# A change to a kernel

A Trainium2 kernel in raw Bass. Each change is traced through the code before it is run; then its result is given, and at the end why.

## The inputs

From the reference program:

~~~python
D_MODEL = 1024
BATCH = 1
SEQ = 256
DEPTH = 2
EPS = 1e-6
HEAD_DIM = 64
Q_BLOCK = 128
LRU_WIDTH = 512
LRU_BLOCKS = 8
LRU_BLOCK = LRU_WIDTH // LRU_BLOCKS
CONV_WIDTH = 4
LRU_C = 8.0
NSA_HEADS = 8
NSA_KV_GROUPS = 2
NSA_HPG = NSA_HEADS // NSA_KV_GROUPS
CMP_LEN = 32
CMP_STRIDE = 16
CMP_HIDDEN = 128
SLC_LEN = 64
SLC_TOPN = 8
WIN = 512
FORCE_SCORE = 1e4
DSA_HEADS = 16
DSA_KV_HEADS = 2
DSA_HPG = DSA_HEADS // DSA_KV_HEADS
IDX_HEADS = 8
IDX_DIM = 64
IDX_TOPK_MAX = 256
D_FF = -(-8 * D_MODEL // (3 * 256)) * 256
NSA_Q = NSA_HEADS * HEAD_DIM
NSA_KV = NSA_KV_GROUPS * HEAD_DIM
IN0_SIZES = (LRU_WIDTH, LRU_WIDTH, NSA_Q, NSA_KV, NSA_KV, NSA_KV, NSA_KV, NSA_KV, NSA_KV, NSA_HEADS * 3)
IN0 = sum(IN0_SIZES)
MIX0 = LRU_WIDTH + NSA_Q
IN1_SIZES = (DSA_HEADS * HEAD_DIM, DSA_KV_HEADS * HEAD_DIM, DSA_KV_HEADS * HEAD_DIM, IDX_HEADS * IDX_DIM, IDX_DIM, IDX_HEADS)
IN1 = sum(IN1_SIZES)
MIX1 = DSA_HEADS * HEAD_DIM
CTX_LEN = 256
GRID_W = 64
SGU_HEADS = 4
def setup_inputs(seed=0):
    out = dict(first_inputs(seed))
    for name, value in second_inputs(seed + 1).items():
        if name != "x":
            out[name + "_2"] = value
    return out
def setup_inputs(seed=0):
    import zlib
    import numpy as np
    out = dict(_drawn_inputs(seed))
    spreads = {}
    factors = {'l0_norm_mix': 3.662,
     'l0_norm_ffn': 3.116,
     'l0_mod_b': 3.351,
     'l0_conv_b': 5.316,
     'l0_lru_ba': 8.0,
     'l0_lru_bx': 8.0,
     'l0_cmp_pe_k': 6.521,
     'l0_cmp_w1_k': 2.673,
     'l1_norm_mix': 3.104,
     'l1_norm_ffn': 3.239,
     'l1_mod_b': 3.961,
     'ctx_2': 3.563,
     'b_ada_2': 4.067,
     'sgu_norm_2': 8.0,
     'b_sgu_2': 8.0,
     'q_lora_norm_2': 8.0,
     'kv_lora_norm_2': 8.0,
     'q_norm_2': 8.0,
     'k_norm_2': 8.0}
    for name, (base, spread) in spreads.items():
        noise = np.random.default_rng([zlib.crc32(name.encode()), seed]).standard_normal(out[name].shape)
        drawn = base * np.exp(spread * noise) if base else spread * noise
        out[name] = __import__('jax').numpy.asarray(drawn.astype(out[name].dtype))
    for name, factor in factors.items():
        out[name] = (out[name] * factor).astype(out[name].dtype)
    return out
~~~

## The kernel

This version passes the check below. Parts that the changes do not touch are left out, as marked.

~~~python
from contextlib import ExitStack
import numpy as np
import concourse.bass as bass
from concourse import mybir
F32 = mybir.dt.float32
ACT = mybir.ActivationFunctionType
ALU = mybir.AluOpType
X = mybir.AxisListType.X
P = 128
D = 1024
DC = D // P
T = 256
NT = T // P
F = 2816
FC = F // P
EPS = 1e-6
HD = 64
# ... lines 18 to 22 left out
CMP_LEN, CMP_STRIDE = 32, 16
# ... lines 24 to 27 left out
GE = P // CAP
# ... lines 29 to 55 left out
def ada(matrix, first=0, end=12):
    return [("ada", matrix, s) for s in range(first, end)]
ADA_AT = {
# ... lines 59 to 96 left out
    for layer in range(2):
# ... lines 98 to 106 left out
def program(nc, A):
    ctx = ExitStack()
    with ctx:
        def sb(name, cols):
            return ctx.enter_context(nc.sbuf_tensor(name, [P, cols], F32))
        def sem(name):
            return ctx.enter_context(nc.semaphore(name))
# ... lines 114 to 116 left out
        hT_ = sb("hT", DC * T)
        tab = sb("tab", C_ROPE - C_CAUSAL)
        ones = sb("ones", P)
# ... lines 120 to 124 left out
        small = sb("small", 232)
# ... lines 126 to 128 left out
        banks = [ctx.enter_context(nc.psum_tensor(f"bank{i}", [P, 512], F32)) for i in range(8)]
# ... lines 130 to 132 left out
        xT, cT, hT = v3(xT_, 0, DC, T), v3(cT_, 0, DC, T), v3(hT_, 0, DC, T)
# ... lines 134 to 148 left out
        MODO = [0, 48, 96, 192]
        def mod(matrix, seg, c, n=1, cond=0):
            if matrix < 2:
                o = MODO[matrix] + seg * 8 + c
                return mods[:, o:o + n]
            o = MODO[matrix] + (seg * 8 + c) * 2 + cond
            return mods[:, o:o + 2 * n - 1:2] if n > 1 else mods[:, o:o + 1]
# ... lines 156 to 159 left out
        for k, key in enumerate(pieces):
# ... lines 161 to 166 left out
        slot_of, before, landed, count = [], [], [], [0] * MOE_SLOTS
        freed = [-1] * SLOTS + [None] * (MOE_SLOTS - SLOTS)
        for k, key in enumerate(pieces):
# ... lines 170 to 183 left out
        slot_loaded = [sem(f"slot_loaded{i}") for i in range(MOE_SLOTS)]
        slots_released = sem("slots_released")
        loads, early_loads = sem("loads"), sem("early_loads")
        tab_loaded, x_loaded, ctx_loaded = sem("tab_loaded"), sem("x_loaded"), sem("ctx_loaded")
        row_loads = sem("row_loads")
        out_copied, stored = sem("out_copied"), sem("stored")
        pe_to_dve, dve_read = sem("pe_to_dve"), sem("dve_read")
        pe_to_act, act_read = sem("pe_to_act"), sem("act_read")
        pe_phase, act_phase, dve_phase = sem("pe_phase"), sem("act_phase"), sem("dve_phase")
        dve_chain, act_chain = sem("dve_chain"), sem("act_chain")
        dve_made_for_pe, act_made_for_pe = sem("dve_made_for_pe"), sem("act_made_for_pe")
# ... lines 195 to 202 stand in the diff
        ada_product_done = sem("ada_product_done")
        gu_ready, silu_ready, act_ready = sem("gate_up_ready"), sem("silu_ready"), sem("act_ready")
        acc_ready = sem("acc_ready")
        scores_ready, negmax_ready, exp_done = sem("scores_ready"), sem("negmax_ready"), sem("exp_done")
        probs_ready, turned, turned_copied = sem("probs_ready"), sem("turned"), sem("turned_copied")
        index_added = sem("index_added")
        gathered, xs_ready = sem("gathered"), sem("xs_ready")
        gu_done, hid_silu, hid_ready = sem("gu_done"), sem("hid_silu"), sem("hid_ready")
        hid_turned, hid_copied, y_ready, y_read = sem("hid_turned"), sem("hid_copied"), sem("y_ready"), sem("y_read")
        weights_ready, weights_turned = sem("weights_ready"), sem("weights_turned")
        spread_done, spread_added = sem("spread_done"), sem("spread_added")
# ... lines 214 to 272 left out
        yT = v3(scr, 0, DC, T)
# ... lines 274 to 276 left out
        actT = af.take(4, T)
# ... lines 278 to 320 left out
        xs = [ax.take(DC, P) for _ in range(2)]
# ... lines 322 to 334 left out
        def source(key):
# ... lines 336 to 358 left out
            if kind == "out":
                layer, half = key[1:]
# ... lines 361 to 403 left out
        def _(sp):
            sp.dma_start(tab[:, :], A["shape_tables"][:, C_CAUSAL:C_ROPE]).then_inc(tab_loaded, 16)
            sp.dma_start(tok_in[:, :, :], A["x"][0].rearrange("(t p) d -> p t d", p=P)).then_inc(x_loaded, 16)
            def load_small():
                o = 0
                for n in VEC_NAMES[2]:
                    sp.dma_start(vec_rows[o:o + VEC_ROWS[n], 2, :], vector_rows(n)).then_inc(loads, 16)
# ... lines 411 to 416 left out
                for i, n in enumerate(("l0_cmp_pe_k", "l0_cmp_pe_v")):
                    for j in range(2):
                        sp.dma_start(pe_rows[:, i * P + j * HD:i * P + j * HD + HD], A[n]).then_inc(loads, 16)
# ... lines 420 to 437 left out
            def load_ada(layer, first, end):
                pieces_ = ada_beside_ffn(layer)
                before = len(ada_ops[0]) if layer else 0
                for i in range(first, min(end, len(pieces_))):
                    if i == 0:
                        sp.wait_ge(slots_released, index[("out", layer, 0)][0] + 1)
                    if i >= ADA_SLOTS:
                        sp.wait_ge(ada_product_done,
# ... lines 446 to 449 left out
                    sp.dma_start(ada_slots[at % ADA_SLOTS], src).then_inc(ada_slot_loaded[at % ADA_SLOTS], 16)
            k = 0
            while k < len(pieces):
                key = pieces[k]
                if before[k] >= 0:
                    sp.wait_ge(slots_released, before[k] + 1)
                for (p0, p1), (o, n), src in source(key):
                    dst = slot(k)[p0:p1, o:o + n]
                    if len(src.shape) == 3:
                        dst = dst.rearrange("p (a b) -> p a b", a=src.shape[1])
                    sp.dma_start(dst, src).then_inc(slot_loaded[slot_of[k]], 16)
                if k in ada_at:
                    load_ada(*ada_at[k])
                k += 1
# ... lines 464 to 470 stand in the diff
                if key == ("mla", 0) \
                        and ("mla", 0) not in pieces[:k - 1]:
                    sp.wait_ge(ada_cols, ada_total)
                    for l in range(2):
                        sp.dma_start(v3(wrt, l * P, DC, NE),
# ... lines 476 to 478 left out
                if key == ("mla", 1) and pieces[k - 3][0] == "moe":
                    sp.wait_ge(slots_released, k - 2)
                    load_rows(1)
            sp.wait_ge(out_copied, DC // 2)
            sp.dma_start(A["out"][0].rearrange("(t p) d -> p t d", p=P), tok_in[:, :, :]).then_inc(stored, 16)
            sp.wait_ge(stored, 16)
# ... lines 485 to 490 stand in the diff
            return [(qt, cp, g) for qt in range(NT) for cp in range(4) for g in range(2)]
        def mla_units():
            return [(qt, h) for qt in range(NT) for h in range(MH)]
# ... lines 494 to 500 stand in the diff
            def mm(out, lhsT, rhs, start=True, stop=True, signal=None):
                ins = nc.tensor.matmul(out, lhsT, rhs, start=start, stop=stop, skip_group_check=True)
                if signal is not None:
                    ins.then_inc(signal, 1)
                elif owed:
                    owed.pop(0)
                    ins.then_inc(slots_released, 1)
                return ins
# ... lines 509 to 519 left out
            def from_dve():
                n["from_dve"] += 1
                pe.wait_ge(dve_made_for_pe, n["from_dve"])
            def from_act():
                n["from_act"] += 1
                pe.wait_ge(act_made_for_pe, n["from_act"])
            def bank_for_dve():
                k = n["dve"]
                n["dve"] += 1
                if k >= 2:
                    pe.wait_ge(dve_read, k - 1)
                return banks[k % 2]
            def bank_for_act():
                k = n["act"]
                n["act"] += 1
                if k >= 2:
                    pe.wait_ge(act_read, k - 1)
                if n["turned"] > n["columns_read"]:
                    pe.wait_ge(ada_read, n["turned"])
                    n["columns_read"] = n["turned"]
                return banks[2 + k % 2]
            def use(key):
                k = n["piece"]
                assert pieces[k] == key, (pieces[k], key)
                n["piece"] += 1
                pe.wait_ge(slot_loaded[slot_of[k]], landed[k])
                return slot(k)
            def release():
                owed.append(1)
            def settle():
# ... lines 550 to 577 stand in the diff
                k = n["ada"] - 1
                matrix, s = ada_log[-1]
                lo, m = (0, 1) if matrix < 2 else (1, 2)
                pe.wait_ge(ada_copied, k + 1)
# ... lines 582 to 586 left out
            def ada_pieces(keys, turn_last=True):
                for key in keys:
                    w = use(key).rearrange("p (c n) -> p c n", c=DC)
                    k = n["ada"]
                    if k >= 1:
                        pe.wait_ge(ada_copied, k)
                    if n["act"] > n["jobs_read"]:
                        pe.wait_ge(act_read, n["act"])
                        n["jobs_read"] = n["act"]
                    for c in range(DC):
                        j = c % 4
                        mm(banks[2][32 * j:32 * j + 32, :], csil[:, c, :], w[:, c, :], start=(c < 4),
                           stop=(c >= 4), signal=ada_rows if c == DC - 1 else None)
                    release()
                    if n["ada"] > n["turned"]:
                        ada_columns()
                        n["turned"] += 1
                    n["ada"] += 1
                    ada_log.append(key[1:])
                if turn_last and n["ada"] > n["turned"]:
                    ada_columns()
                    n["turned"] += 1
            def ada_sum(products):
# ... lines 610 to 613 left out
                if n["act"] > n["jobs_read"]:
                    pe.wait_ge(act_read, n["act"])
# ... lines 616 to 620 left out
            def ada_turn():
                k = n["ada"] - 1
                pe.wait_ge(ada_copied, k + 1)
                pe.wait_ge(ada_read, k)
                for j in range(4):
# ... lines 626 to 655 stand in the diff
                for s in range(steps):
                    nf = min(4, FC - 4 * s)
                    wg = use(("wg", layer, s))[:, 0:DC * nf * P].rearrange("p (c n) -> p c n", c=DC)
                    wu = use(("wu", layer, s))[:, 0:DC * nf * P].rearrange("p (c n) -> p c n", c=DC)
                    for k in range(nf):
                        f = 4 * s + k
                        b = banks[(f_base + f) % 2]
                        if f >= 2:
                            pe.wait_ge(act_ready, f_base + f - 1)
# ... lines 665 to 672 stand in the diff
                            mm(b[:, T:2 * T], wu[:, c, k * P:(k + 1) * P], hT[:, c, :],
                               start=(c == 0), stop=(c == DC - 1),
                               signal=gu_ready if c == DC - 1 else None)
                        if k > 0:
                            if k == 1:
                                wd = use(("wd", layer, s))[:, 0:nf * D].rearrange("p (c n) -> p c n", c=nf)
                            down(f - 1, wd, k - 1, False)
                        if f - 1 in done:
                            ada_sum(before + 32 * (done[f - 1] + 1))
                        if f - 2 in done:
                            ada_turn()
                    release()
                    release()
                    down(4 * s + nf - 1, wd, nf - 1, True)
                n["gu"] += FC
                settle()
# ... lines 689 to 720 left out
            b = bank_for_dve()
            for t in range(2):
                rows = sum(VEC_ROWS[m] for m in VEC_NAMES[t])
                turn(b[:, t * P:t * P + rows], vec_rows[0:rows, t, :], pe_to_dve if t else None)
            pe.wait_ge(x_loaded, 16)
# ... lines 726 to 734 stand in the diff
            for i in range(2):
# ... lines 736 to 743 stand in the diff
            release()
            w = use(("in0", 0)).rearrange("p (c n) -> p c n", c=DC)
            for m in range(LC):
                b = bank_for_act()
                to_T(b[:, 0:T], w, m * P, P, signal=pe_to_act)
            release()
            w = use(("in0", 2)).rearrange("p (c n) -> p c n", c=DC)
# ... lines 751 to 835 left out
            def V(i, ptu):
# ... lines 837 to 844 left out
                for s, vt in enumerate((vs0, vw0)):
                    for k in range(nb):
                        last = s == 1 and k == nb - 1
                        mm(o, vt[:, k, lo:lo + HD], ptu[:, (s * nb + k) * P:(s * nb + k + 1) * P],
                           start=False, stop=last, signal=pe_to_dve if last and g else None)
# ... lines 850 to 863 stand in the diff
                to_T_halves(b[:, 0:T], wq, (m * HD, m * HD), pe_to_act if m % 2 else pe_to_dve)
            release()
            release()
            w = use(("in1", 2)).rearrange("p (c n) -> p c n", c=DC)
            w3 = use(("in1", 3))[:, 0:DC * 328].rearrange("p (c n) -> p c n", c=DC)
            b = bank_for_act()
            to_T(b[:, 0:T], w, 0, P, signal=pe_to_act)
# ... lines 871 to 910 left out
            def V1(i, ptu):
# ... lines 912 to 916 left out
                for s in range(2):
                    for k in range(nb):
                        last = k == nb - 1
                        mm(b[lo:lo + HD, s * P:(s + 1) * P], v1[:, k, lo:lo + HD],
                           ptu[:, (s * nb + k) * P:(s * nb + k + 1) * P], start=(k == 0), stop=last,
# ... lines 922 to 937 stand in the diff
                        to_T(banks[4][:, c * T:(c + 1) * T], w, 256 + c * P, P)
                w2 = use(("in2", layer, 2))[:, 0:DC * 192].rearrange("p (c n) -> p c n", c=DC)
                to_T_halves(banks[5][:, T:2 * T], (w2, w2), (P, P))
                to_T(banks[5][:, 0:T], w2, 0, P, signal=pe_made_for_act)
                if full_:
                    b = bank_for_dve()
# ... lines 944 to 1068 left out
                from_dve()
                release()
                release()
                attention(len(units2), S2, V2, lambda i: nk // P, pt2, pr2)
                mixed()
                out_proj([("out2", layer, 0), ("out2", layer, 1)], yT)
# ... lines 1075 to 1082 stand in the diff
                for t in range(NT):
                    to_tok(b[:, t * NE:(t + 1) * NE], wr, 0, NE, t, h=mhT, signal=pe_to_dve if t else None)
                def turn_tokens(t):
                    for half in range(2):
                        b = bank_for_act()
# ... lines 1088 to 1103 left out
            def experts(layer, streams):
# ... lines 1105 to 1148 left out
                for g in range(NG):
                    pe.wait_ge(xs_ready, n["xs"])
                    for kind in range(2):
                        for s4 in range(4):
                            w = use(("moe", layer, kind, g, s4)).rearrange("p (e s n) -> p e s n", e=GE, s=2)
                            for c2 in range(2):
                                c = 2 * s4 + c2
                                for i, s in enumerate(streams):
                                    for j in range(GE):
                                        last = c2 == 1 and i == ns - 1 and j == GE - 1
# ... lines 1159 to 1176 left out
                    for f in range(4):
                        w = use(("moe", layer, 2, g, f)).rearrange("p (e n) -> p e n", e=GE)
                        for i, s in enumerate(streams):
                            if f == 0:
                                pe.wait_ge(hid_copied, halves_ + g * ns + i + 1)
                            for half in range(2):
                                for j in range(GE):
                                    last = half == 1 and i == ns - 1 and j == GE - 1
# ... lines 1185 to 1203 left out
        def _(act):
# ... lines 1205 to 1211 left out
            def link(ins):
                n["chain"] += 1
                ins.then_inc(act_chain, 1)
                act.wait_ge(act_chain, n["chain"])
            def job():
                k = n["act"]
                n["act"] += 1
                act.wait_ge(pe_to_act, k + 1)
                return banks[2 + k % 2]
            def from_dve():
                n["from_dve"] += 1
                act.wait_ge(dve_made_for_act, n["from_dve"])
# ... lines 1224 to 1239 stand in the diff
                    act.wait_ge(xn_ready, n["xn"])
                    nc.scalar.activation(dst[:, c, :], xn_[:, c, :], ACT.Identity, bias=B(c),
                                         scale=scale(c) if scale else 1.0).then_inc(h_ready, 1)
            def norm(src, dst, xn_, B, std_, sq, chunks=True, scale=None):
                norm_sums(src, std_, sq, chunks)
                if B:
                    norm_shift(dst, xn_, B, scale)
            def ada_pieces(count):
                for _ in range(count):
                    k = n["ada"]
                    n["ada"] += 1
                    act.wait_ge(ada_rows, k + 1)
                    if k >= 2:
                        act.wait_ge(ada_cols, k - 1)
                    nc.scalar.copy(brow[:, (k % 2) * 512:(k % 2 + 1) * 512], banks[2][:, :])\
                        .then_inc(ada_copied, 1)
            def ffn(layer):
                done = ada_group_done(layer)
                preload(ACT.Silu)
                for f in range(FC):
                    k = n["gu"]
                    n["gu"] += 1
                    act.wait_ge(gu_ready, k + 1)
                    if f >= 2:
                        act.wait_ge(act_ready, k - 1)
                    nc.scalar.activation(sil[:, k % 2, :], banks[k % 2][:, 0:T], ACT.Silu)\
                        .then_inc(silu_ready, 1)
                    if f - 1 in done:
                        ada_pieces(1)
            def attention(N, segs, pr_, pt_, scale, nb_of, sums, negs, fill=0):
# ... lines 1270 to 1272 left out
                for i in range(N + 2):
                    if i >= 2:
                        u = u0 + i - 2
                        nb = nb_of(i - 2)
                        act.wait_ge(turned, u + 1)
                        nc.scalar.copy(pt_[:, u % 2, 0:nb * P], banks[6 + u % 2][:, 0:nb * P])\
                            .then_inc(turned_copied, 1)
                    if i < N:
# ... lines 1281 to 1284 left out
                        for s in range(segs):
                            ins = nc.scalar.activation(
                                pr_[:, u % 2, s * nk:(s + 1) * nk], banks[4 + u % 2][:, s * nk:(s + 1) * nk],
                                ACT.Exp, bias=negs[:, (u % 2) * 2 + s:(u % 2) * 2 + s + 1],
                                scale=scale_of(i),
# ... lines 1290 to 1387 left out
            def mixers(layer, stream):
                full_ = stream == 1 or layer == 0
                src = xT if stream else cT
                cond = 0 if stream else 1
# ... lines 1392 to 1403 left out
                nc.scalar.activation(lrs, lrs, ACT.Sqrt).then_inc(act_made_for_dve, 1)
                ms = small[:, 112:114]
                if full_:
                    b = job()
                    nc.scalar.activation(uT, b[:, :].rearrange("p (c t) -> p c t", c=2),
                                         ACT.Gelu_apprx_tanh).then_inc(act_read, 1)
                    b = job()
                    nc.scalar.activation(vg, b[:, :].rearrange("p (c t) -> p c t", c=2),
                                         ACT.Gelu_apprx_tanh).then_inc(act_read, 1)
                    act.wait_ge(act_read, n["act"])
# ... lines 1414 to 1418 left out
                for g in range(2):
                    b = banks[6 + g][:, :].rearrange("p (c t) -> p c t", c=2)
                    nc.scalar.activation(ksq[:, g], b, ACT.Square)
                    nc.scalar.activation(kTn[:, g::2, T * stream:T * stream + T], b, ACT.Identity,
                                         scale=vec("k_nope", layer))
                act.drain().then_inc(act_made_for_pe, 1)
                for t in range(NT):
                    b = job()
                    nc.scalar.copy(vv[:, 2 * stream + t, :], b[:, :]).then_inc(act_read, 1)
                if full_:
# ... lines 1429 to 1436 left out
                    nc.scalar.activation(qraw if stream else qTr, b, ACT.Identity,
                                         scale=vec("q_rope", layer)).then_inc(act_read, 1)
# ... lines 1439 to 1442 left out
                nc.scalar.activation(rk, rk, ACT.Sqrt)
                act.drain().then_inc(act_made_for_dve, 1)
                if full_:
                    from_dve()
                    nc.scalar.activation(rqs, rqs, ACT.Sqrt).then_inc(act_made_for_dve, 1)
                    units2 = mla_units()
# ... lines 1449 to 1454 stand in the diff
                from_dve()
                norm(src, mhT, mxn, lambda c: mod(2 + layer, 3, c, 1, cond), mstd, mhT, False)
                from_dve()
                scores = small[:, 128:160] if stream == 0 else small[:, 200:232]
                nc.scalar.activation(scores, scores, ACT.Exp).then_inc(act_made_for_dve, 1)
                for t in range(NT):
                    for half in range(2):
                        b = job()
                        nc.scalar.copy(xtok[stream][:, t, half * 512:(half + 1) * 512], b[:, :]).then_inc(act_read, 1)
# ... lines 1464 to 1507 left out
        def _(dve):
# ... lines 1509 to 1516 left out
            def link(ins):
                n["chain"] += 1
                ins.then_inc(dve_chain, 1)
                dve.wait_ge(dve_chain, n["chain"])
            def job():
                k = n["dve"]
                n["dve"] += 1
                dve.wait_ge(pe_to_dve, k + 1)
                return banks[k % 2]
            def from_act():
                n["from_act"] += 1
                dve.wait_ge(act_made_for_dve, n["from_act"])
            tt, ts_, stt = nc.vector.tensor_tensor, nc.vector.tensor_scalar, nc.vector.scalar_tensor_tensor
# ... lines 1530 to 1542 stand in the diff
                        ins = tt(xn_[:, c, :], src[:, c, :], std_, ALU.mult)
                    else:
                        ins = stt(xn_[:, c, :], src[:, c, :], A_(c), std_, ALU.mult, ALU.mult)
                    if dst is not None:
                        ins.then_inc(xn_ready, 1)
# ... lines 1548 to 1562 stand in the diff
                    dve.wait_ge(ada_cols, n["ada"])
                    if matrix < 2:
                        src, dst = banks[3][:, 0:4], mods[:, MODO[matrix] + 4 * s:MODO[matrix] + 4 * s + 4]
                        bias = vec(f"l{matrix}_mod_b", 4 * s, 4)
                    else:
                        src = banks[3][:, 0:8].rearrange("p (a b) -> p a b", b=2)
                        o = MODO[matrix] + 8 * s
                        dst = mods[:, o:o + 8].rearrange("p (a b) -> p a b", b=2)
                        bias = bc(vec("b_ada_2", (matrix - 2) * 48 + 4 * s, 4), 2, [P, 4, 2])
                    tt(dst, src, bias, ALU.add).then_inc(ada_read, 1)
                dve.wait_ge(ada_read, n["ada"])
# ... lines 1574 to 1578 left out
            def ada_batch(layer, first, end):
                for k in range(first, end):
                    i, matrix, s, cond, row, c = ada_ops[layer][k]
# ... lines 1582 to 1587 left out
                    acc = ada_acc[:, group % 2, row % 4, :]
# ... lines 1589 to 1597 left out
            def ada_group(layer, g):
                n["ada"] += 1
                dve.wait_ge(ada_cols, n["ada"])
                turned = banks[3][:, :].rearrange("p (j r) -> p j r", j=4)
                for _, matrix, s, cond, row, c in ada_ops[layer][32 * g:32 * g + 32]:
                    if c < DC - 1:
                        continue
                    if matrix < 2:
                        dst = mods[:, MODO[matrix] + 4 * s:MODO[matrix] + 4 * s + 4]
                        bias = vec(f"l{matrix}_mod_b", 4 * s, 4)
                    else:
                        dst = mods[:, MODO[matrix] + 8 * s + cond:MODO[matrix] + 8 * s + cond + 7:2]
                        bias = vec("b_ada_2", (matrix - 2) * 48 + 4 * s, 4)
                    ins = tt(dst, turned[:, :, 32 * (row % 4)], bias, ALU.add)
                ins.then_inc(ada_read, 1)
            def ffn(layer):
                done, upto = ada_group_done(layer), ada_upto(layer)
                n["ada_first"] = n["ada"]
                for f in range(FC):
                    k = n["gu"]
                    n["gu"] += 1
                    dve.wait_ge(silu_ready, k + 1)
                    tt(actT[:, f % 4, :], sil[:, k % 2, :], banks[k % 2][:, T:2 * T], ALU.mult)\
                        .then_inc(act_ready, 1)
                    ada_batch(layer, upto[f - 1] if f else 0, upto[f])
                    if f - 2 in done:
                        ada_group(layer, done[f - 2])
                n["groups"] += len(done)
                dve.wait_ge(ada_read, n["ada"])
            def attention(N, segs, pr_, scale, nb_of, sums, negs, gate, V, every, fill=()):
                u0 = n["unit"]
                rs = small[:, 94:98]
                for i in range(N + 3):
                    if i < N:
# ... lines 1632 to 1638 left out
                        if callable(scale):
                            ts_(ng, ng, scale(i), None, ALU.mult).then_inc(negmax_ready, 1)
                        else:
                            ts_(ng, ng, FLOOR, -scale, ALU.max, ALU.mult).then_inc(negmax_ready, 1)
# ... lines 1643 to 1664 left out
            negs, sums = small[:, 84:88], small[:, 88:92]
            rqs, neg_rqs = small[:, 120:128], small[:, 100:108]
            nc.vector.memset(halves[0:HD, 0:32], 1.0)
            nc.vector.memset(halves[0:HD, 32:64], 0.0)
            nc.vector.memset(halves[HD:P, 0:32], 0.0)
# ... lines 1670 to 1675 stand in the diff
            dve.drain().then_inc(dve_made_for_pe, 1)
            b = job()
            for t in range(2):
                rows = sum(VEC_ROWS[m] for m in VEC_NAMES[t])
                ins = nc.vector.tensor_copy(vecs[:, t * P:t * P + rows], b[:, t * P:t * P + rows])
            ins.then_inc(dve_read, 1)
            dve.drain().then_inc(dve_made_for_act, 1)
            for c in range(0, DC, 2):
                b = job()
                nc.vector.tensor_copy(xT[:, c:c + 2, :], b[:, :].rearrange("p (a b) -> p a b", a=2))\
                    .then_inc(dve_read, 1)
# ... lines 1687 to 1694 left out
            nc.vector.tensor_copy(peT, b[:, 384:448]).then_inc(dve_read, 1)
            dve.drain().then_inc(dve_made_for_act, 1)
            link(nc.vector.memset(axp[:, :, 0:3], 0.0))
            for m in range(LC):
                b = job()
                nc.vector.tensor_copy(axp[:, m, 3:], b[:, 0:T]).then_inc(dve_read, 1)
                dve.wait_ge(dve_read, n["dve"])
# ... lines 1702 to 1724 left out
            ts_(s_, s_, -8.0, None, ALU.mult).then_inc(dve_made_for_act, 1)
            for kv in range(2):
                b = job()
                src = b[:, :].rearrange("p (g b l) -> p g l b", g=2, l=CMP_STRIDE)
# ... lines 1729 to 1814 left out
            for t in range(NT):
# ... lines 1816 to 1832 left out
                src = idx[:, t, 0:nk]
                wk = work[:, t, 0:nk]
                for r in range(TOPK // 8):
                    link(nc.vector.max(m8, src))
                    link(nc.vector.match_replace(wk, m8, src, TAKEN))
                    src = wk
# ... lines 1839 to 1852 left out
            def mixers(layer, stream):
                full_ = stream == 1 or layer == 0
                src = xT if stream else cT
                cond = 0 if stream else 1
# ... lines 1857 to 1900 left out
                if full_:
# ... lines 1902 to 1905 left out
                    for c in range(2):
                        b = job()
                        nc.vector.tensor_copy(acs[:, :, c, :], b[:, :].rearrange("p (s n) -> p s n", s=2))\
                            .then_inc(dve_read, 1)
                from_act()
                nc.vector.reciprocal(rk, rk).then_inc(dve_made_for_pe, 1)
                if full_:
# ... lines 1913 to 1918 left out
                    nc.vector.tensor_copy(rqs.rearrange("p (t h) -> p t h", t=NT),
                                          b[:, 0:T].rearrange("p (t h r) -> p t h r", t=NT, h=MH)[:, :, :, 0])\
                        .then_inc(dve_read, 1)
                    dve.drain().then_inc(dve_made_for_act, 1)
                keys = slice(T * stream, T * stream + T)
                for g in range(2):
# ... lines 1925 to 1927 left out
                    half = slice(g * HD, (g + 1) * HD)
                    tt(kTr[half, :, keys], bc(krg[half], 1, [HD, 2, T]), spread[half], ALU.mult)\
                        .then_inc(dve_read, 1)
# ... lines 1931 to 1944 left out
                ins.then_inc(dve_read, 1)
# ... lines 1946 to 1949 left out
                if stream:
                    b = job()
                    bv = b[:, :].rearrange("p (c t) -> p c t", c=2)
                    tt(rb, bv, bc(sin, 1, [P, 2, T]), ALU.mult).then_inc(dve_read, 1)
                    dve.wait_ge(dve_read, n["dve"])
                    tt(qTr, ra, rb, ALU.add)
                dve.drain().then_inc(dve_made_for_pe, 1)
                for c in range(2):
                    b = job()
                    nc.vector.tensor_copy(yT[:, 2 + c, :], b[:, 0:T]).then_inc(dve_read, 1)
                units2 = mla_units()
                nk = 2 * T if stream else T
                def V2(i, b):
                    qt, h = units2[i]
# ... lines 1964 to 1970 stand in the diff
                link(scale_cols(8, 2 + layer, 4, cond))
                dve.drain().then_inc(dve_made_for_act, 1)
                norm(src, mhT, mxn, mstd, lambda c: ac(8, c))
                share = aff[stream]
                m2 = small[:, 100:102]
# ... lines 1976 to 1978 left out
                tt(share, lg, bc(m2, 2, [P, NT, NE]), ALU.subtract).then_inc(dve_read, 1)
# ... lines 1980 to 1987 left out
                nc.vector.memset(zrow, 0.0).then_inc(dve_read, 1)
# ... lines 1989 to 1999 left out
                for t in range(NT):
                    one = pm[stream][:, t, :].rearrange("p (e s) -> p e s", e=NE)
                    ins = tt(one, bc(iota1, 1, [P, NE, CAP]), bc(place[:, t, :], 2, [P, NE, CAP]), ALU.is_equal)
                    ins.then_inc((dve_read, dve_made_for_pe)[t], 1)
            def experts(layer, streams):
# ... lines 2005 to 2018 left out
                def add_spread(g):
                    for s in streams:
                        dst = (cT, xT)[s]
# ... lines 2022 to 2116 left out
~~~

## The check

Each version is built for the chip and then run in the instruction-level simulator with its race detector on. The run must end, and the outputs must be finite and agree with the reference within bounds. A version can fail by a data race, a semaphore race, a deadlock, NaN or inf, wrong values, a read of memory that it has not written, or a refusal by the build. The simulator fills memory that was never written with NaN and refuses most reads of bytes that still belong to an earlier tile.

## Change 1, to the kernel above

~~~diff
--- before.py
+++ after.py
@@ -195,8 +195,7 @@
         dve_made_for_act, act_made_for_dve = sem("dve_made_for_act"), sem("act_made_for_dve")
         pe_made_for_act, pe_made_for_dve = sem("pe_made_for_act"), sem("pe_made_for_dve")
         x_ready = sem("x_ready")
-        squares_ready, var_ready = sem("squares_ready"), sem("var_ready")
-        std_ready, xn_ready, h_ready = sem("std_ready"), sem("xn_ready"), sem("h_ready")
+        squares_ready, xn_ready, h_ready = sem("squares_ready"), sem("xn_ready"), sem("h_ready")
         ada_rows, ada_copied = sem("ada_rows"), sem("ada_copied")
         ada_cols, ada_read = sem("ada_cols"), sem("ada_read")
         ada_slot_loaded = [sem(f"ada_slot_loaded{i}") for i in range(ADA_SLOTS)]
@@ -464,7 +463,7 @@
                 if key == ("in0", 1):
                     load_small()
                 if key == ("in1", 3):
-                    sp.wait_ge(acc_ready, 8)
+                    sp.wait_ge(acc_ready, 16)
                     sp.wait_ge(ada_product_done, len(ada_ops[0]))
                     sp.dma_start(tok_in2[:, :, :], A["ctx_2"][0].rearrange("(t p) d -> p t d", p=P))\
                         .then_inc(ctx_loaded, 16)
@@ -485,6 +484,9 @@
         N_LOADS = 16 * (len(VEC_NAMES[2]) + 6 + 4 + 1)
         N_EARLY = 16 * (len(VEC_NAMES[0]) + len(VEC_NAMES[1]))
         LAYERS = 2
+        CHUNKS = (0, 2, 4, 6, 1, 3, 5, 7)
+        eps = small[:, 119:120]
+        std_written = []
         def nsa_units():
             return [(qt, c, g) for qt in range(NT) for c in range(4) for g in range(2)]
         def dsa_units():
@@ -494,7 +496,7 @@
         @block.tensor
         def _(pe):
             n = {"dve": 0, "act": 0, "columns_read": 0, "jobs_read": 0, "piece": 0, "phase": 0, "ln": 0, "unit": 0, "ada": 0, "gu": 0,
-                 "squares": 0, "h": 0, "turned": 0, "from_act": 0, "from_dve": 0, "moe_bank": 0, "xs": 0,
+                 "squares": 0, "x": 0, "h": 0, "fresh": False, "turned": 0, "from_act": 0, "from_dve": 0, "moe_bank": 0, "xs": 0,
                  "weights": 0, "spread": 0}
             ada_log = []
             owed = []
@@ -550,28 +552,58 @@
                 while owed:
                     owed.pop(0)
                     pe.drain().then_inc(slots_released, 1)
+            def sum_squares(b, sq, i):
+                n["squares"] += 1
+                pe.wait_ge(squares_ready, n["squares"])
+                mm(b[:, 0:T], ones[:, :], sq[:, CHUNKS[i], :], start=(i == 0), stop=(i == DC - 1),
+                   signal=pe_to_act if i == DC - 1 else None)
             def norm(sq, modulated=True):
-                b = bank_for_dve()
-                for c in range(DC):
-                    n["squares"] += 1
-                    pe.wait_ge(squares_ready, n["squares"])
-                    mm(b[:, 0:T], ones[:, :], sq[:, c, :], start=(c == 0), stop=(c == DC - 1),
-                       signal=pe_to_dve if c == DC - 1 else None)
+                b = bank_for_act()
+                for i in range(DC):
+                    sum_squares(b, sq, i)
                 if modulated:
                     n["h"] += 1
+                    n["fresh"] = True
+            def finish(parts, sq, modulated=True):
+                lag = 1 if len(parts) > 1 else 3
+                b = bank_for_act() if sq is not None else None
+                for i in range(DC + lag if sq is not None else DC):
+                    if i < DC:
+                        c = CHUNKS[i]
+                        if sq is None and i >= 4:
+                            pe.wait_ge(x_ready, n["x"] + i - 3)
+                        for j, (lhs, rhs) in enumerate(parts):
+                            last = j == len(parts) - 1
+                            mm(banks[4 + c // 2][:, (c % 2) * T:(c % 2 + 1) * T], lhs[:, c * P:(c + 1) * P], rhs,
+                               start=False, stop=last, signal=acc_ready if last else None)
+                    if i == DC - 1:
+                        release()
+                    if sq is not None and i >= lag:
+                        sum_squares(b, sq, i - lag)
+                n["x"] += DC
+                if sq is not None and modulated:
+                    n["h"] += 1
+                    n["fresh"] = True
             def wait_h(c):
                 pe.wait_ge(h_ready, (n["h"] - 1) * DC + c + 1)
+            def wait_fresh(c):
+                if n["fresh"]:
+                    wait_h(c)
+                    n["fresh"] = c < DC - 1
             def to_T(out, w, o, m, h=hT, signal=None):
                 for c in range(DC):
+                    wait_fresh(c)
                     mm(out, w[:, c, o:o + m], h[:, c, :], start=(c == 0), stop=(c == DC - 1),
                        signal=signal if c == DC - 1 else None)
             def to_T_halves(out, ws, offsets, signal=None):
                 for c in range(DC):
+                    wait_fresh(c)
                     for g in range(2):
                         mm(out[g * HD:(g + 1) * HD, :], ws[g][:, c, offsets[g]:offsets[g] + HD], hT[:, c, :],
                            start=(c == 0), stop=(c == DC - 1), signal=signal if c == DC - 1 and g else None)
             def to_tok(out, w, o, m, t, h=hT, signal=None):
                 for c in range(DC):
+                    wait_fresh(c)
                     mm(out, h[:, c, t * P:(t + 1) * P], w[:, c, o:o + m], start=(c == 0),
                        stop=(c == DC - 1), signal=signal if c == DC - 1 else None)
             def ada_columns():
@@ -626,30 +658,31 @@
                     turn(banks[3][:, j * P:(j + 1) * P], brow[:, (k % 2) * 512 + j * P:(k % 2) * 512 + (j + 1) * P],
                          ada_cols if j == 3 else None)
                 n["turned"] += 1
-            def accumulate(out_bank0, lhs, rhs, first, last):
+            def accumulate(lhs, rhs, first):
                 for c in range(DC):
-                    b = banks[out_bank0 + c // 2]
-                    mm(b[:, (c % 2) * T:(c % 2 + 1) * T], lhs[:, c * P:(c + 1) * P], rhs,
-                       start=first and c % 2 == 0, stop=last,
-                       signal=acc_ready if last and c % 2 else None)
+                    mm(banks[4 + c // 2][:, (c % 2) * T:(c % 2 + 1) * T], lhs[:, c * P:(c + 1) * P], rhs,
+                       start=first and c % 2 == 0, stop=False)
             def mixed():
                 pe.wait_ge(dve_read, n["dve"])
                 pe.wait_ge(exp_done, n["unit"])
                 pe.wait_ge(turned_copied, n["unit"])
-            def out_proj(keys, y):
-                for half, key in enumerate(keys):
-                    w = use(key).rearrange("p (c n) -> p c n", c=4)
-                    for k in range(4):
-                        accumulate(4, w[:, k, :], y[:, half * 4 + k, :], half == 0 and k == 0,
-                                   half == 1 and k == 3)
-                    release()
-            def ffn(layer):
+            def out_proj(keys, y, sq=None):
+                w = use(keys[0]).rearrange("p (c n) -> p c n", c=4)
+                for k in range(4):
+                    accumulate(w[:, k, :], y[:, k, :], k == 0)
+                release()
+                w = use(keys[1]).rearrange("p (c n) -> p c n", c=4)
+                finish([(w[:, k, :], y[:, 4 + k, :]) for k in range(4)], sq)
+            def ffn(layer, modulated):
                 steps = -(-F // 512)
                 done = ada_group_done(layer)
                 before = len(ada_ops[0]) if layer else 0
                 def down(f, wdp, k, rel):
                     pe.wait_ge(act_ready, f_base + f + 1)
-                    accumulate(4, wdp[:, k, :], actT[:, f % 4, :], f == 0, f == FC - 1)
+                    if f == FC - 1:
+                        finish([(wdp[:, k, :], actT[:, f % 4, :])], hT, modulated)
+                        return
+                    accumulate(wdp[:, k, :], actT[:, f % 4, :], f == 0)
                     if rel:
                         release()
                 f_base = n["gu"]
@@ -665,8 +698,7 @@
                         elif f == 0:
                             pe.wait_ge(dve_read, n["dve"])
                         for c in range(DC):
-                            if f == 0:
-                                wait_h(c)
+                            wait_fresh(c)
                             mm(b[:, 0:T], wg[:, c, k * P:(k + 1) * P], hT[:, c, :], start=(c == 0),
                                stop=(c == DC - 1))
                         for c in range(DC):
@@ -726,9 +758,8 @@
             turn_stream(tok_in, bank_for_dve, pe_to_dve)
             from_dve()
             from_act()
-            ada_pieces(ADA_AT["start"][:1], False)
             norm(hT)
-            ada_pieces(ADA_AT["start"][1:])
+            ada_pieces(ADA_AT["start"])
             pe.wait_ge(loads, N_LOADS)
             b = bank_for_dve()
             turn(b[:, 0:third_rows], vec_rows[0:third_rows, 2, :])
@@ -736,8 +767,6 @@
                 turn(b[:, 384 + i * 32:416 + i * 32], pe_rows[:, i * P:(i + 1) * P],
                      pe_to_dve if i == 1 else None)
             w = use(("in0", 1)).rearrange("p (c n) -> p c n", c=DC)
-            for c in range(DC):
-                wait_h(c)
             for m in range(LC):
                 b = bank_for_dve()
                 to_T(b[:, 0:T], w, m * P, P, signal=pe_to_dve)
@@ -850,14 +879,10 @@
             ada_pieces(ADA_AT["lru"])
             attention(len(units), S, V, lambda i: 2 * (units[i][0] + 1), pt, pr, ADA_AT["attention0"])
             mixed()
-            out_proj([("out", 0, 0), ("out", 0, 1)], yT)
+            out_proj([("out", 0, 0), ("out", 0, 1)], yT, hT)
             settle()
-            norm(hT)
-            ffn(0)
-            norm(hT)
+            ffn(0, True)
             ada_pieces(ADA_AT["norm1"])
-            for c in range(DC):
-                wait_h(c)
             wq = [use(("in1", s)).rearrange("p (c n) -> p c n", c=DC) for s in range(2)]
             for m in range(8):
                 b = bank_for_act() if m % 2 else bank_for_dve()
@@ -922,16 +947,12 @@
                            signal=pe_to_dve if last and s and g else None)
             attention(len(units1), S1, V1, lambda i: 2 * (units1[i][0] + 1), pt1, pr1)
             mixed()
-            out_proj([("out", 1, 0), ("out", 1, 1)], yT)
+            out_proj([("out", 1, 0), ("out", 1, 1)], yT, hT)
             settle()
-            norm(hT)
-            ffn(1)
-            norm(hT, False)
+            ffn(1, False)
             def mixers(layer, stream):
                 full_ = stream == 1 or layer == 0
                 norm(hT)
-                for c in range(DC):
-                    wait_h(c)
                 if full_:
                     w = use(("in2", layer, 1)).rearrange("p (c n) -> p c n", c=DC)
                     for c in range(2):
@@ -1075,8 +1096,6 @@
                 settle()
             def route(layer, stream):
                 norm(mhT)
-                for c in range(DC):
-                    wait_h(c)
                 pe.wait_ge(row_loads, 32)
                 wr = v3(wrt, layer * P, DC, NE)
                 b = bank_for_dve()
@@ -1224,16 +1243,15 @@
             def preload(function):
                 nc.scalar.activation(small[:, 118:119], ones[:, 0:1], function)
             def norm_sums(src, std_, sq, chunks=True):
-                k = n["ln"]
-                n["ln"] += 1
-                for c in range(DC):
+                preload(ACT.Sqrt)
+                for c in CHUNKS:
                     if chunks:
                         n["x"] += 1
                         act.wait_ge(x_ready, n["x"])
                     nc.scalar.activation(sq[:, c, :], src[:, c, :], ACT.Square).then_inc(squares_ready, 1)
-                preload(ACT.Sqrt)
-                act.wait_ge(var_ready, k + 1)
-                nc.scalar.activation(std_, std_, ACT.Sqrt).then_inc(std_ready, 1)
+                b = job()
+                nc.scalar.activation(std_, b[:, 0:T], ACT.Sqrt, bias=eps, scale=1.0 / D).then_inc(act_read, 1)
+                std_written.append(n["act"])
             def norm_shift(dst, xn_, B, scale=None):
                 for c in range(DC):
                     n["xn"] += 1
@@ -1449,6 +1467,7 @@
                     nk = 2 * T if stream else T
                     attention(len(units2), 1, pr2, pt2, lambda i: rqs[:, i:i + 1], lambda i: nk // P, sums,
                               negs)
+                    n["x"] += DC
             def route(layer, stream):
                 src = xT if stream else cT
                 cond = 0 if stream else 1
@@ -1530,13 +1549,9 @@
             def bc(ap, axis, shape):
                 return ap.unsqueeze(axis).to_broadcast(shape)
             def norm_root(std_):
-                k = n["ln"]
+                dve.wait_ge(act_read, std_written[n["ln"]])
                 n["ln"] += 1
-                b = job()
-                ts_(std_, b[:, 0:T], 1.0 / D, EPS, ALU.mult, ALU.add).then_inc(var_ready, 1)
-                dve.wait_ge(std_ready, k + 1)
-                nc.vector.reciprocal(std_, std_).then_inc(dve_read, 1)
-                dve.wait_ge(dve_read, n["dve"])
+                link(nc.vector.reciprocal(std_, std_))
             def norm_scale(src, dst, xn_, std_, A_):
                 for c in range(DC):
                     if A_ is None:
@@ -1548,15 +1563,13 @@
             def norm(src, dst, xn_, std_, A_=None):
                 norm_root(std_)
                 norm_scale(src, dst, xn_, std_, A_)
-            def residual(dst, gate, normed=True):
-                for c in range(DC):
-                    if c % 2 == 0:
-                        n["acc"] += 1
-                        dve.wait_ge(acc_ready, n["acc"])
+            def residual(dst, gate):
+                for c in CHUNKS:
+                    n["acc"] += 1
+                    dve.wait_ge(acc_ready, n["acc"])
                     ins = stt(dst[:, c, :], banks[4 + c // 2][:, (c % 2) * T:(c % 2 + 1) * T], gate(c),
                               dst[:, c, :], ALU.mult, ALU.add)
-                    if normed:
-                        ins.then_inc(x_ready, 1)
+                    ins.then_inc(x_ready, 1)
             def ada_pieces(keys):
                 for _, matrix, s in keys:
                     n["ada"] += 1
@@ -1670,6 +1683,7 @@
             nc.vector.memset(halves[HD:P, 32:64], 1.0)
             nc.vector.memset(csil_[:, :], 0.0)
             nc.vector.memset(ones[:, :], 1.0)
+            nc.vector.memset(eps, EPS)
             dve.wait_ge(tab_loaded, 16)
             nc.vector.tensor_reduce(selector[:, 0:3], ident.rearrange("p (j i) -> p i j", j=4)[:, 0:3, :],
                                     X, ALU.add)
@@ -1964,7 +1978,7 @@
                     nc.vector.tensor_copy(yT[:, 4 + h, qt * P:(qt + 1) * P], b[:, 0:P]).then_inc(dve_read, 1)
                 attention(len(units2), 1, pr2, lambda i: neg_rqs[:, i:i + 1], lambda i: nk // P, sums, negs,
                           None, V2, 1)
-                residual(src, lambda c: mod(2 + layer, 2, c, 1, cond), False)
+                residual(src, lambda c: mod(2 + layer, 2, c, 1, cond))
             def route(layer, stream):
                 src = xT if stream else cT
                 cond = 0 if stream else 1
~~~

### Trace

1. Inventory, in diff order.
 - Semaphores `var_ready` and `std_ready` go.
 - SP: the wait before the `tok_in2` load changes from `acc_ready` 8 to 16.
 - New names: `CHUNKS`, `eps = small[:, 119:120]`, and the Python list `std_written`.
 - PE: counters `x` and `fresh` are added. `norm` moves its sum from banks 0/1 to `bank_for_act` (banks 2/3) with signal `pe_to_act`. `finish` and `wait_fresh` are new.
 - PE: `accumulate` loses its signal; `out_proj` and `ffn` end in `finish` (banks 4 to 7, `acc_ready` per chunk).
 - PE: explicit `wait_h` loops go, and at the start `norm` comes before all the `ada_pieces`.
 - ACT: `norm_sums` takes CHUNKS order and a job, and writes `std_`. `mixers` adds DC to `n["x"]`.
 - DVE: `norm_root` waits on `act_read`; `residual` uses CHUNKS and always increments `x_ready`; `eps` gets a memset.

2. `acc_ready` count. Before, 4 increments per residual (odd `c` only), so 8 meant `out` 0 plus `ffn(0)`. Now there is one per chunk: 8 per residual, 16 for the same two. `residual` adds one per chunk and waits 1..8, then 9..16. The sixteenth increment belongs to the last down-projection matmul, as the eighth did. SP keeps its meaning.

3. Bank sharing in `finish`. The order 0,2,4,6,1,3,5,7 visits banks 4,5,6,7,4,5,6,7. Does PE write chunk 1 in bank 4 while DVE reads chunk 0 there?
 - Lag 1 (four parts): before i=4, `sum_squares` indices 0 to 2 have been issued, each behind `squares_ready`. A square of chunk 0 follows `x_ready`, which follows the DVE read.
 - Lag 3 (one part): iteration i=3 does `sum_squares` 0, so i=4 follows index 0; i=7 follows index 3.
 - No `sq`: i=4 waits `x_ready` at n["x"]+1, and i=7 at n["x"]+4.
 In all three, DVE may still be reading only the three previous indices, which lie in other banks. No collision.

4. Could `finish` wait on itself? At i=1 with lag 1, PE waits for square 0. That needs `x_ready` 1, which needs `acc_ready` 1, sent by chunk 0's last matmul already issued. Lag 3 ends at i=10 with index 7, which needs chunk 7, issued at i=7. ACT takes `for c in CHUNKS`, DVE takes CHUNKS, and PE reads `sq[:, CHUNKS[i], :]`, so the three orders agree.

5. `x_ready` totals. Four chunked residuals give 32 on DVE, and PE's `n["x"]` is also 32 when `mixers` begins. In `mixers`, `out_proj(..., yT)` waits 33 to 36 and DVE increments 33 to 40. ACT adds DC inside `if full_`, and PE's `out_proj` also sits with full work. Any other incrementer would be in left-out lines; none is printed.

6. Slot releases. In `ffn`, wg and wu are owed before the last `down`. The single-part matmuls carry `acc_ready` and pay nothing; unsignalled square sums pay. wd becomes owed at i=7, after its last matmul is issued. Sum index 4 can pay it, and PE matmuls complete in program order, so the payment follows all reads of wd. Index 7 signals `pe_to_act`, and `settle()` drains any rest.

7. Banks 2 and 3 are also the modulation banks.
 - Before a sum, `bank_for_act` waits `act_read` k-1 and, if `turned > columns_read`, `ada_read`. A DVE column read implies the ACT row copy from bank 2 preceded it.
 - `ada_turn` ends with `n["turned"] += 1`, so the `ffn` groups are covered.
 - After a sum, `ada_pieces` and `ada_sum` wait `act_read` at `n["act"]`, which now includes the norm job.
 - In `ffn`, DVE reaches `ada_group` inside its f loop, ahead of `residual`, so the new `ada_read` wait in `finish` is met without `finish`.

8. Start order. PE now needs squares before sending `ada_rows`. If ACT called `ada_pieces(1)` before `norm_sums`, both would stop. Those ACT lines are left out. The old `False` for `turn_last` let PE pass without needing the row copy before `norm`, which fits ACT summing first but does not prove it. This place stays open, with no printed line showing a fault.

9. `norm_sums` and `norm_root`. The sum job is matched: one `bank_for_act`, one `job()`, one `act_read`. The DVE job and its `dve_read` increment vanish together, so `n["dve"]` still agrees. `std_written.append(n["act"])` records the job's own increment, and DVE indexes it by `n["ln"]`. The ACT block is printed ahead of DVE, so the list is filled first if blocks are traced in text order.

10. Removed wait: `dve.wait_ge(dve_read, n["dve"])` guarded the reciprocal against `norm_scale`. `link` waits on the reciprocal's own `dve_chain` increment, which satisfies the Trainium skill's VectorE warning that a read after a write on that engine needs a semaphore. Where `norm_sums` waits `x_ready`, the residual's x writes reach `norm_scale` through `x_ready`, squares, PE and `act_read`.

11. `eps`. Memset over [P,1] precedes `dve.drain().then_inc(dve_made_for_pe, 1)` and the later drain for ACT. The norm's squares come from xT, copied later than that memset. A [P,1] fp32 bias and an immediate scale are legal: the ScalarE page of the Trainium skill gives `func(scale * in + bias)`, so the value is sqrt(sum/D + EPS), as before. Column 119 lies between the preload's 118 and `rqs` at 120; no printed slice covers it. `preload` reads `ones`, set in the same memset group.

12. `wait_fresh`. The first product after a norm waits h chunks 0 to 7 in turn, then clears the flag. `to_T`, `to_T_halves`, `to_tok` and the gate loop all have it; the up loop follows all eight gate chunks. `ffn(1, False)` does not raise `fresh` and does not count h. The first result signals at c=7, so consumers still follow the whole shift. Writing banks 4 and 5 in `mixers` after h chunk 0 is enough: that chunk follows earlier DVE and ACT reads.

13. New writer of `std_`. Can ACT overwrite it while DVE `norm_scale` reads? For shifted norms ACT waits all eight `xn_ready` first. After the final norm of `ffn(1)` there is no shift, so the next `mixers` norm needs another DVE-to-ACT edge. Its opening lines, and which std buffer it uses, are left out. No race can be shown.

14. `hT` as square scratch during `finish`. The last gate and up matmuls precede the last `down` on PE, and squares follow its `acc_ready`; `out_proj` reads `yT`, separate from `hT`. Safe.

15. Weighing. Counts, banks, releases and `std_` handoff all balance in printed lines. The riskiest new access is PE writing the second half of a bank in `finish` beside the DVE read. It is closed by `pe.wait_ge(squares_ready, n["squares"])` and `pe.wait_ge(x_ready, n["x"] + i - 3)`. Steps 8 and 13 leave some risk of a deadlock or a race in unseen lines. The forecast is a pass.

Verdict before the run: it passes the check (chance of passing: 75 in 100).

### Result

The version passed the check.

## Why change 1 passed

A near version failed with a data race:

~~~text
PsumBankConflict: PSUM bank conflict (core 0): PE WRITE(bank4) and the earlier DVE READ(bank4) both use PSUM bank 4, partitions 0-31, and nothing orders them: the earlier instruction is DVE instruction #1158 and engine PE is only synchronized with DVE instructions through #1157.
[cut]
~~~

From that version to this one (the hunks that bear on the fault; one other is left out):

~~~diff
--- before.py
+++ after.py
@@ -497,5 +497,5 @@
         def _(pe):
             n = {"dve": 0, "act": 0, "columns_read": 0, "jobs_read": 0, "piece": 0, "phase": 0, "ln": 0, "unit": 0, "ada": 0, "gu": 0,
-                 "squares": 0, "h": 0, "fresh": False, "turned": 0, "from_act": 0, "from_dve": 0, "moe_bank": 0, "xs": 0,
+                 "squares": 0, "x": 0, "h": 0, "fresh": False, "turned": 0, "from_act": 0, "from_dve": 0, "moe_bank": 0, "xs": 0,
                  "weights": 0, "spread": 0}
             ada_log = []
@@ -571,4 +571,6 @@
                     if i < DC:
                         c = CHUNKS[i]
+                        if sq is None and i >= 4:
+                            pe.wait_ge(x_ready, n["x"] + i - 3)
                         for j, (lhs, rhs) in enumerate(parts):
                             last = j == len(parts) - 1
@@ -579,4 +581,5 @@
                     if sq is not None and i >= lag:
                         sum_squares(b, sq, i - lag)
+                n["x"] += DC
                 if sq is not None and modulated:
                     n["h"] += 1
@@ -1466,4 +1468,5 @@
                     attention(len(units2), 1, pr2, pt2, lambda i: rqs[:, i:i + 1], lambda i: nk // P, sums,
                               negs)
+                    n["x"] += DC
             def route(layer, stream):
                 src = xT if stream else cT
@@ -1561,5 +1564,5 @@
                 norm_root(std_)
                 norm_scale(src, dst, xn_, std_, A_)
-            def residual(dst, gate, normed=True):
+            def residual(dst, gate):
                 for c in CHUNKS:
                     n["acc"] += 1
@@ -1567,6 +1570,5 @@
                     ins = stt(dst[:, c, :], banks[4 + c // 2][:, (c % 2) * T:(c % 2 + 1) * T], gate(c),
                               dst[:, c, :], ALU.mult, ALU.add)
-                    if normed:
-                        ins.then_inc(x_ready, 1)
+                    ins.then_inc(x_ready, 1)
             def ada_pieces(keys):
                 for _, matrix, s in keys:
@@ -1977,5 +1979,5 @@
                 attention(len(units2), 1, pr2, lambda i: neg_rqs[:, i:i + 1], lambda i: nk // P, sums, negs,
                           None, V2, 1)
-                residual(src, lambda c: mod(2 + layer, 2, c, 1, cond), False)
+                residual(src, lambda c: mod(2 + layer, 2, c, 1, cond))
             def route(layer, stream):
                 src = xT if stream else cT
~~~

The easiest place to break was `finish` with `sq is None`, the mixer's `out_proj(..., yT)`. `CHUNKS` visits banks 4, 5, 6, 7, then 4, 5, 6, 7 again, and `acc_ready` now fires per chunk. DVE may therefore read chunk 0 in bank 4 while PE goes on to write chunk 1 there. `pe.wait_ge(x_ready, n["x"] + i - 3)` holds PE at i = 4 until DVE has finished chunk 0. With `sq`, `sum_squares` gives the same order through `squares_ready`.

The near version lacks that wait, and its mixer residual, called with `False`, never increments `x_ready`. Its message names a PE write and an earlier DVE read of bank 4 with nothing ordering them. DVE #1158 is likely the residual's first `stt`, and #1157 likely the last work covered by `mixed()`. The message does not name the code lines. The PE line `n["x"] += DC` in `finish` keeps later chunk waits in step with the eight added increments.

The original kernel signalled `acc_ready` only on odd `c`, after both halves of a bank were written. The message states the rule: both accesses use one bank and the same partitions, so they need an order. The PSUM skill page agrees, per bank and 32-partition quadrant.

On a chip. No chip run of this version is shown, and a pass in the simulator leaves that open.

The trace in hindsight. The forecast was right. Step 3 decided it: it counted the bank revisit for all three forms of `finish`, including the one without `sq`, and step 5 checked the counter behind it. Recounted: four earlier residuals give 32, PE waits 33 to 36, and DVE increments 33 to 40.

Steps 8 and 13 rested on left-out ACT and mixer lines, and were marked so. Step 5 left other `x_ready` incrementers unseen, and step 9 assumed that blocks are traced in text order. The pass settles, for the simulator, the deadlock doubt at the start, the `std_` overwrite doubt and the filling of `std_written`.

To carry over. When a per-bank completion signal is split into per-half signals so that the reader starts earlier, check in every mode of the writer that its return to a bank waits for the reader of the first half. Check also that each counter of the reader's signal includes the new increments.
